# A change to a kernel

A Trainium2 kernel in Tile for eight cores. Each change is traced through the code before it is run; then its result is given, and at the end why.

## The inputs

From the reference program:

~~~python
D_MODEL = 1024
BATCH = 1
SEQ = 2048
DEPTH = 1
CHUNK = 64
NORM_EPS = 1e-6
ATT_HEADS = 8
ATT_HEAD_DIM = 64
ATT_WIDTH = ATT_HEADS * ATT_HEAD_DIM
LEFT_CHUNKS = 8
BAND_CHUNKS = LEFT_CHUNKS + 1
MAX_REL_DIST = 256
N_REL = 2 * MAX_REL_DIST + 1
MLSTM_HEADS = 4
MLSTM_HEAD_DIM = 128
MLSTM_WIDTH = MLSTM_HEADS * MLSTM_HEAD_DIM
CONV_WIDTH = 4
D_FF = 4 * D_MODEL
IN_SIZES = (ATT_WIDTH, ATT_WIDTH, ATT_WIDTH,
            MLSTM_WIDTH, MLSTM_WIDTH, MLSTM_WIDTH, MLSTM_WIDTH,
            MLSTM_HEADS, MLSTM_HEADS,
            D_MODEL, D_MODEL)
D_IN = 3 * ATT_WIDTH + 4 * MLSTM_WIDTH + 2 * MLSTM_HEADS + 2 * D_MODEL
kernel_name = "hybrid_gated_chunkattn_mlstm_block"
_drawn_inputs = setup_float32
def setup_float32(seed: int = 0) -> dict:
    key = jax.random.key(0)
    ks = jax.random.split(key, 16)
    f32 = jnp.float32
    nrm = lambda k, shape, scale: jax.random.normal(k, shape, f32) * scale
    return {
        "x": nrm(ks[0], (BATCH, SEQ, D_MODEL), 1.0),
        "mix_norm_g": 1.0 + nrm(ks[1], (DEPTH, D_MODEL), 0.02),
        "w_in": nrm(ks[2], (DEPTH, D_MODEL, D_IN), D_MODEL ** -0.5),
        "conv_w": nrm(ks[3], (DEPTH, CONV_WIDTH, 2 * MLSTM_WIDTH), CONV_WIDTH ** -0.5),
        "conv_b": nrm(ks[4], (DEPTH, 2 * MLSTM_WIDTH), 0.01),
        "b_igate": nrm(ks[5], (DEPTH, MLSTM_HEADS), 0.1),
        "b_fgate": 3.0 + 3.0 * jax.random.uniform(ks[6], (DEPTH, MLSTM_HEADS), f32),
        "rel_bias": nrm(ks[7], (DEPTH, ATT_HEADS, N_REL), 0.2),
        "mh_norm_g": 1.0 + nrm(ks[8], (DEPTH, MLSTM_WIDTH), 0.02),
        "w_att_proj": nrm(ks[9], (DEPTH, ATT_WIDTH, D_MODEL), ATT_WIDTH ** -0.5),
        "w_mlstm_proj": nrm(ks[10], (DEPTH, MLSTM_WIDTH, D_MODEL), MLSTM_WIDTH ** -0.5),
        "w_out": nrm(ks[11], (DEPTH, D_MODEL, D_MODEL), D_MODEL ** -0.5),
        "ffn_norm_g": 1.0 + nrm(ks[12], (DEPTH, D_MODEL), 0.02),
        "w_up": nrm(ks[13], (DEPTH, D_MODEL, D_FF), D_MODEL ** -0.5),
        "w_down": nrm(ks[14], (DEPTH, D_FF, D_MODEL), D_FF ** -0.5),
        "final_norm_g": 1.0 + nrm(ks[15], (D_MODEL,), 0.02),
    }
def setup_float32(seed=0):
    import zlib
    import numpy as np
    out = dict(_drawn_inputs(seed))
    spreads = {}
    factors = {'mix_norm_g': 4.739,
     'conv_b': 64.0,
     'b_igate': 200.0,
     'rel_bias': 6.763,
     'mh_norm_g': 78.421,
     'ffn_norm_g': 11.096,
     'final_norm_g': 22.894}
    for name, (base, spread) in spreads.items():
        noise = np.random.default_rng([zlib.crc32(name.encode()), seed]).standard_normal(out[name].shape)
        drawn = base * np.exp(spread * noise) if base else spread * noise
        out[name] = __import__('jax').numpy.asarray(drawn.astype(out[name].dtype))
    for name, factor in factors.items():
        out[name] = (out[name] * factor).astype(out[name].dtype)
    return out
def setup_inputs():
    return {k: jnp.asarray(v).astype(jnp.bfloat16) for k, v in setup_float32(0).items()}
~~~

## The kernel

This version passes the check below. Parts that the changes do not touch are left out, as marked.

~~~python
import math
import numpy as np
import concourse.bass as bass
from concourse import mybir
from concourse.libnrt import CoreAddress
from concourse.replica_groups import get_dma_mask_from_physical, logical_to_physical_core_id
F32 = mybir.dt.float32
BF16 = mybir.dt.bfloat16
ACT = mybir.ActivationFunctionType
ALU = mybir.AluOpType
AX = mybir.AxisListType
ENG = mybir.EngineType
GROUPS = [list(range(8))]
# ... lines 14 to 20 stand in the diff
    dst = logical_to_physical_core_id(l - l % 8 + rank, arm.node_id_4)
    a = CoreAddress.from_physical(dst)
    mask = get_dma_mask_from_physical(src, dst)
    return dict(pid=a.pnc, routing_id=a.rid, dma_engine_mask=mask), bin(mask).count("1")
def arrivals(arm, rank):
    l = arm.logical
    dst = logical_to_physical_core_id(l, arm.node_id_4)
    src = logical_to_physical_core_id(l - l % 8 + rank, arm.node_id_4)
    return bin(get_dma_mask_from_physical(src, dst)).count("1")
def kernel(tc, ins, outs):
    nc = tc.nc
    pools = []
    def open_pool(cm):
        p = cm.__enter__()
        pools.append(cm)
        return p
    def close_pool():
        pools.pop().__exit__(None, None, None)
# ... lines 39 to 46 stand in the diff
    dram = open_pool(tc.tile_pool(name="dram", bufs=1, space=bass.MemoryType.DRAM))
    mid = open_pool(tc.sbuf_pool(name="mid", bufs=1))
    work = open_pool(tc.sbuf_pool(name="work", bufs=2))
    rt = np.zeros((8, 24), np.float32)
    for r in range(8):
        rt[r, 0:8] = [0.0 if q < r else NEG for q in range(8)]
        rt[r, 8:16] = [1.0 if q < r else 0.0 for q in range(8)]
        rt[r, 16] = 0.0 if r == 0 else 1.0
        rt[r, 17] = NEG if r < 2 else 0.0
        rt[r, 18] = NEG if r < 1 else 0.0
    rtab = nc.inline_tensor(rt, name="rank_mask")
    ct = np.zeros((P, 4, P), np.float32)
    ct[:, 0, :] = np.eye(P)
    ct[:, 1, :] = np.eye(P)[::-1]
# ... lines 61 to 124 stand in the diff
    nc.vector.tensor_copy(out=idb[:], in_=idf)
    lnsc = math.log(1.0 / math.sqrt(128.0))
# ... lines 127 to 133 stand in the diff
    xn = mid.tile([P, 2, 1024], BF16, name="xn", tag="Q")
    xnT = act.tile([P, 8, 260], BF16, name="xnT")
    parT = const.tile([P, 60], F32, name="parT")
    jks = mid.tile([P, 2, 1032], BF16, name="jks", tag="N")
# ... lines 138 to 148 stand in the diff
            nc.tensor.transpose(tp[:, k, :], xn[:, i, k * P:(k + 1) * P], idb[:])
        o = slice(3 + i * P, 3 + (i + 1) * P)
# ... lines 151 to 167 stand in the diff
                             start=(k == 0), stop=(k == 7))
        return ps
    def tokM(wt, i, ps):
        for k in range(8):
# ... lines 172 to 184 stand in the diff
    nc.gpsimd.tensor_copy(out=gbc[:], in_=gbr[:])
    parh = const.tile([P, 40], F32, name="parh")
    nc.gpsimd.tensor_scalar(out=parh[:], in0=parT[:, 8:48], scalar1=0.5, scalar2=None, op0=ALU.mult)
# ... lines 188 to 209 stand in the diff
    av(0)
    for f in range(4):
        ps = featT(wk, f, 256, 3, mm())
        nc.vector.tensor_copy(out=kvs[:, f * 256:(f + 1) * 256], in_=ps[:, 0:256])
    av(1)
    band(0)
    band(1)
    for arm in tc.SwitchCoreId([ENG.Pool]):
        r = arm.logical % 8
        for d in (1, 2):
            rt_, _ = route(arm, (r + d) % 8)
            cc_kv.remote_dma(halo[:, 2 - d, :], kvs[:], remote_sem=cc_kv.sems[d - 1], **rt_)
        for d in (1, 2):
            cc_kv.wait_inc(cc_kv.sems[d - 1], arrivals(arm, (r - d) % 8), acquire=[halo[:, 2 - d, :]])
    kv_cm.__exit__(None, None, None)
    stall = mid.tile([P, 8, 532], BF16, name="stall")
    st_cm = tc.collective(replica_groups=GROUPS, shared_outs=[stall[:]], sems=1, stream="st")
    cc_st = st_cm.__enter__()
# ... lines 228 to 235 stand in the diff
    fr = mid.tile([4, 256], F32, name="fr")
# ... lines 237 to 259 stand in the diff
    conv = []
    def u_conv(wt, f, F):
        ps = featT(wt, f, 259, 0, mm())
        nc.scalar.copy(out=raw[:, F, 0:259], in_=ps[:, 0:259])
        cv = work.tile([P, 256], F32, name="cv", tag="cv", bufs=4)
        def center():
            nc.scalar.activation(out=cv[:], in_=ps[:, 3:259], func=ACT.Identity, scale=cwh[:, 3, F:F + 1], bias=cbh[:, F:F + 1])
        t0 = work.tile([P, 2, 256], F32, name="t0", tag="t0", bufs=3)
        for j in range(2):
            nc.gpsimd.tensor_tensor(out=t0[:, j, :], in0=raw[:, F, j:j + 256], in1=cwh[:, j, F:F + 1].to_broadcast([P, 256]), op=ALU.mult)
        nc.gpsimd.tensor_tensor(out=t0[:, 0, :], in0=t0[:, 0, :], in1=t0[:, 1, :], op=ALU.add)
        def taps():
            nc.vector.scalar_tensor_tensor(out=cv[:], in0=raw[:, F, 2:258], scalar=cwh[:, 2, F:F + 1], in1=cv[:],
                                           op0=ALU.mult, op1=ALU.add)
            nc.vector.tensor_add(out=cv[:], in0=cv[:], in1=t0[:, 0, :])
        def silu():
            th = work.tile([P, 256], F32, name="th", tag="th", bufs=2)
# ... lines 277 to 281 left out
    def half_tok(wt, i, c):
        ps = mm()
        for k in range(8):
            nc.tensor.matmul(ps[:, 0:256], lhsT=xnT[:, k, 3 + i * P:3 + (i + 1) * P], rhs=wt[:, k, c * 256:(c + 1) * 256],
                             start=(k == 0), stop=(k == 7))
        return ps
    def u_mv(i, c):
        ps = half_tok(wmv, i, c)
        nc.scalar.copy(out=v1[:, i, 2 * c:2 * c + 2, 0:128], in_=ps[:, 0:256].rearrange("p (h d) -> p h d", h=2))
    def u_mo(i, c):
        ps = half_tok(wmo, i, c)
        sl = so[:, i, c * 256:(c + 1) * 256]
        nc.scalar.activation(out=sl, in_=ps[:, 0:256], func=ACT.Tanh, scale=0.5)
        later.append(lambda: nc.vector.tensor_scalar(out=sl, in0=sl, scalar1=1.0, scalar2=None, op0=ALU.add))
    gw = {}
    def u_gate(b, f):
        if f % 4 == 0:
# ... lines 299 to 319 stand in the diff
        t = st_[p]
        s_t, mx = t["s"][hh], t["mx"]
        nc.vector.tensor_tensor_reduce(out=s_t[:, 0:640], in0=s_t[:, 0:640], in1=bq[i][:, 2 * f + hh, :], scale=1.0, scalar=-3.0e38,
                                       op0=ALU.add, op1=ALU.max, accum_out=mx[:, 0, hh:hh + 1])
        nc.vector.tensor_scalar(out=mx[:, 1, hh:hh + 1], in0=mx[:, 0, hh:hh + 1], scalar1=-1.0, scalar2=None, op0=ALU.mult)
    def a_exp(p, hh):
        t = st_[p]
        s_t, mx = t["s"][hh], t["mx"]
        pe = work.tile([P, 640], BF16, name="pe", tag="pe", bufs=4)
        nc.scalar.activation(out=pe[:], in_=s_t[:, 0:640], func=ACT.Exp, bias=mx[:, 1, hh:hh + 1], accum_out=mx[:, 2, hh:hh + 1])
        t["pe"][hh] = pe
    def a_tr(p, hh):
        t = st_[p]
        pt = ps1.tile([P, 5, P], BF16, name="pt", tag="pt", bufs=1)
        for n in range(5):
            nc.tensor.transpose(pt[:, n, :], t["pe"][hh][:, n * P:(n + 1) * P], idb[:])
        t["pt"] = pt
# ... lines 337 to 343 stand in the diff
        t["pT"][hh] = pT
    def a_pv(p):
        i, f = divmod(p, 4)
        t = st_.pop(p)
        mx = t["mx"]
        o_t = mm("o")
        for hh in range(2):
            h = 2 * f + hh
            for n in range(5):
                g = n + i
                b, half = (halo[:, g // 2, :], g % 2) if g < 4 else (kvs[:, :], g - 4)
                vv = b[:, 1024 + half * 512 + h * 64:1024 + half * 512 + (h + 1) * 64]
                nc.tensor.matmul(o_t[:, hh * 64:(hh + 1) * 64], lhsT=t["pT"][hh][:, n, :], rhs=vv, start=(n == 0), stop=(n == 4))
        nc.vector.reciprocal(out=mx[:, 3, :], in_=mx[:, 2, :])
        nc.vector.tensor_tensor(out=on[i][:, f * P:(f + 1) * P].rearrange("p (a d) -> p a d", a=2),
                                in0=o_t[:, 0:P].rearrange("p (a d) -> p a d", a=2),
                                in1=mx[:, 3, :].unsqueeze(2).to_broadcast([P, 2, 64]), op=ALU.mult)
    def att_out(i):
        at = mm("at")
        for f in range(4):
            nc.tensor.matmul(at[:, f * P:(f + 1) * P], lhsT=on[i][:, f * P:(f + 1) * P], rhs=jb[:], start=True, stop=True)
        nc.scalar.copy(out=attT[:, :, i * P:(i + 1) * P], in_=at[:].rearrange("p (f t) -> p f t", f=4))
    def conv_turn():
        todo = conv[:]
        conv.clear()
        for taps, silu in todo:
            taps()
        for taps, silu in todo:
            silu()
# ... lines 373 to 379 stand in the diff
        a_tr(p, 0)
        if n < 8:
# ... lines 382 to 407 stand in the diff
    nbm = mid.tile([P, 4, 2, P], F32, name="nbm")
    col = const.tile([P, 2, 3, 4], F32, name="col")
    acol = const.tile([P, 2, 4], F32, name="acol")
    wcol = const.tile([P, 2, 4], F32, name="wcol")
    def gate_scan():
        nc.vector.scalar_tensor_tensor(out=fr[:], in0=fr[:], scalar=0.0, in1=ab[:], op0=ALU.min, op1=ALU.subtract)
        nc.vector.tensor_tensor_scan(out=R[:, 2, :], data0=onesr[:], data1=fr[:], initial=0.0, op0=ALU.mult, op1=ALU.add)
        nc.vector.tensor_sub(out=R[:, 0, :], in0=gs[0:4, :], in1=R[:, 2, :])
        nc.vector.tensor_tensor_scan(out=R[:, 1, :], data0=onesr[:], data1=R[:, 0, :], initial=-3.0e38, op0=ALU.mult, op1=ALU.max)
        nc.vector.tensor_scalar(out=R[:, 3, :], in0=R[:, 1, :], scalar1=-1.0, scalar2=None, op0=ALU.mult)
        gd = dram.tile([4, 512], F32, name="gd")
        nc.sync.dma_start(out=gd[:], in_=R[:, 2:4, :].rearrange("p a b -> p (a b)"))
        gda = gd[:]
        nc.sync.dma_start(out=nbB[:], in_=bass.AP(tensor=gda.tensor, offset=gda.offset + 256, ap=[[0, P], [512, 4], [1, 256]]))
        nc.sync.dma_start(out=ends[:].rearrange("p h a -> p (h a)"), in_=bass.AP(tensor=gda.tensor, offset=gda.offset + 255, ap=[[0, P], [256, 8]]))
    jb = const.tile([P, P], BF16, name="jb")
# ... lines 424 to 444 left out
    def state_k():
        for i in range(2):
            nc.vector.tensor_tensor(out=wv1[:, i, :, :], in0=v1[:, i, :, :],
                                    in1=wcol[:, i, :].unsqueeze(2).to_broadcast([P, 4, 129]), op=ALU.mult)
            tpk = mm("tpk", BF16)
            for h in range(4):
                nc.tensor.transpose(tpk[:, h * P:(h + 1) * P], qc[:, 4 + h, i * P:(i + 1) * P], idb[:])
            nc.scalar.copy(out=kM[:, i, :], in_=tpk[:, 0:512])
    def state_send():
        for hp in range(2):
            ps = mm()
            for hh in range(2):
                h = hp * 2 + hh
                for i in range(2):
                    nc.tensor.matmul(ps[:, hh * 129:(hh + 1) * 129], lhsT=kM[:, i, h * P:(h + 1) * P], rhs=wv1[:, i, h, :],
                                     start=(i == 0), stop=(i == 1))
            nc.vector.tensor_copy(out=stt_[:, hp * 258:(hp + 1) * 258], in_=ps[:, 0:258])
        inc = cc_st.remote_dma_broadcast_einops(stall[:], stt_[:], remote_sem=cc_st.sems[0], repeat="R p f -> S p R f")
        cc_st.wait_inc(cc_st.sems[0], inc, acquire=[stall[:]])
        st_cm.__exit__(None, None, None)
# ... lines 465 to 469 left out
    def combine():
# ... lines 471 to 495 left out
    def combine_high():
        nc.scalar.activation(out=wr[:, 0:7, :], in_=wr[:, 0:7, :], func=ACT.Exp)
        nc.scalar.activation(out=tsc[:], in_=tsc[:], func=ACT.Exp, scale=-1.0)
        g = nc.gpsimd
        for r in range(7):
            src = stall[:, r, 258:516].rearrange("p (h c) -> p h c", h=2)
            wb = wr[:, r, 2:4].unsqueeze(2).to_broadcast([P, 2, 129])
            g.tensor_tensor(out=cab[:, 1 if r else 0, 2:4, :], in0=src, in1=wb, op=ALU.mult)
            if r:
                g.tensor_tensor(out=cin[:, 2:4, :] if r == 6 else cab[:, 0, 2:4, :], in0=cab[:, 0, 2:4, :], in1=cab[:, 1, 2:4, :], op=ALU.add)
    def combine_low():
        for h in range(2):
            c = cab[:, 0, h, :]
            nc.vector.tensor_scalar(out=c, in0=stall[:, 0, h * 129:(h + 1) * 129], scalar1=wr[:, 0, h:h + 1], scalar2=None, op0=ALU.mult)
            for r in range(1, 7):
                nc.vector.scalar_tensor_tensor(out=cin[:, h, :] if r == 6 else c, in0=stall[:, r, h * 129:(h + 1) * 129],
                                               scalar=wr[:, r, h:h + 1], in1=c, op0=ALU.mult, op1=ALU.add)
    def mlstm_intra(h):
        dd = work.tile([P, 3, P], BF16, name="dd", tag="dd")
        nc.scalar.activation(out=dd[:, 0, :], in_=nbm[:, h, 0, :], func=ACT.Exp, bias=acol[:, 0, h:h + 1])
        nc.scalar.activation(out=dd[:, 1, :], in_=nbB[:, h, P:2 * P], func=ACT.Exp, bias=acol[:, 0, h:h + 1])
        nc.scalar.activation(out=dd[:, 2, :], in_=nbm[:, h, 1, :], func=ACT.Exp, bias=acol[:, 1, h:h + 1])
        sT = mm("sT")
        nc.tensor.matmul(sT[:, 0:256], lhsT=qc[:, 4 + h, 0:128], rhs=qc[:, h, :], start=True, stop=True)
        nc.tensor.matmul(sT[:, 256:384], lhsT=qc[:, 4 + h, 128:256], rhs=qc[:, h, 128:256], start=True, stop=True)
        pm = work.tile([P, 3, P], BF16, name="pm", tag="pm")
        nc.vector.tensor_tensor(out=pm[:], in0=sT[:, 0:384].rearrange("p (a b) -> p a b", a=3), in1=dd[:], op=ALU.mult)
        def out():
            nm_ = mm("nm")
            nc.tensor.matmul(nm_[:, 0:129], lhsT=pm[:, 0, :], rhs=v1[:, 0, h, :], start=True, stop=True)
            nc.tensor.matmul(nm_[:, 129:258], lhsT=pm[:, 1, :], rhs=v1[:, 0, h, :], start=True, stop=False)
            nc.tensor.matmul(nm_[:, 129:258], lhsT=pm[:, 2, :], rhs=v1[:, 1, h, :], start=False, stop=True)
# ... lines 528 to 534 stand in the diff
    def mlstm_inter(i):
        for hp in range(2):
            ps = mm("qc_")
            for hh in range(2):
                h = hp * 2 + hh
                nc.tensor.matmul(ps[:, hh * 129:(hh + 1) * 129], lhsT=qc[:, h, i * P:(i + 1) * P], rhs=cin[:, h, :], start=True, stop=True)
            for hh in range(2):
                h = hp * 2 + hh
                nc.vector.scalar_tensor_tensor(out=hs[:, i, h, :], in0=ps[:, hh * 129:(hh + 1) * 129], scalar=tsc[:, 0, i, h:h + 1],
                                               in1=numl[:, i, h, :], op0=ALU.mult, op1=ALU.add)
                jk = work.tile([P, P], BF16, name="jk2", tag="jk2")
                nc.scalar.activation(out=jk[:], in_=hs[:, i, h, 0:128], func=ACT.Square, accum_out=dn[:, 0, i, h:h + 1])
    def mlstm_norm(i):
        hso = work.tile([P, 512], F32, name="hso", tag="hso", bufs=1)
# ... lines 549 to 555 left out
        nc.vector.tensor_scalar(out=d0, in0=d0, scalar1=1.0 / 128, scalar2=1e-6, op0=ALU.mult, op1=ALU.add)
        rsqrt(dn[:, 2, i, :], d0, 4)
# ... lines 558 to 560 left out
        for h in range(4):
            nc.vector.tensor_scalar(out=ml[:, i, h * P:(h + 1) * P], in0=hso[:, h * P:(h + 1) * P], scalar1=dn[:, 3, i, h:h + 1],
                                    scalar2=None, op0=ALU.mult)
    def mlstm_tr(i):
        tpm = mm("tpm", BF16)
        for h in range(4):
# ... lines 567 to 636 stand in the diff
    close_pool()
    close_pool()
    late = open_pool(tc.sbuf_pool(name="late", bufs=1))
    wlate = open_pool(tc.sbuf_pool(name="wlate", bufs=7))
    work = open_pool(tc.sbuf_pool(name="work3", bufs=2))
    ps3 = open_pool(tc.psum_pool(name="ps3", bufs=1))
    wsrc[0] = wlate
    def m3(nm="m3", dt=F32):
        return ps3.tile([P, 512 if dt == F32 else 1024], dt, name=nm, tag="m3", bufs=5)
# ... lines 646 to 656 stand in the diff
    x2T = late.tile([P, 8, 256], BF16, name="x2T")
    s2 = const.tile([P, 2], F32, name="s2")
    def wout(i, c):
        ps = m3()
        for k in range(8):
            nc.tensor.matmul(ps[:], lhsT=yT[:, k, i * P:(i + 1) * P], rhs=wo[k // 4][:, k % 4, c * 512:(c + 1) * 512],
                             start=(k == 0), stop=(k == 7))
        sl = slice(c * 512, (c + 1) * 512)
        nc.vector.scalar_tensor_tensor(out=x2b[:, i, sl], in0=ps[:], scalar=0.5, in1=xt[:, i, sl], op0=ALU.mult, op1=ALU.add)
        nc.vector.scalar_tensor_tensor(out=x2[:, i, sl], in0=ps[:], scalar=0.5, in1=xt[:, i, sl], op0=ALU.mult, op1=ALU.add)
    def x2_transpose(i, c):
        tp = m3("tp", BF16)[:, 0:512].rearrange("p (k t) -> p k t", k=4)
        for k in range(4):
            nc.tensor.transpose(tp[:, k, :], x2b[:, i, c * 512 + k * P:c * 512 + (k + 1) * P], idb[:])
        nc.vector.tensor_tensor(out=x2T[:, c * 4:(c + 1) * 4, i * P:(i + 1) * P], in0=tp,
                                in1=fgT[:, c * 4:(c + 1) * 4].unsqueeze(2).to_broadcast([P, 4, P]), op=ALU.mult)
# ... lines 673 to 680 left out
    def up(wt, j, f, t0, t1):
        ps = m3()
# ... lines 683 to 711 left out
        wsrc[0] = wlate if j < 5 else wpool
# ... lines 713 to 726 left out
    def send(j, src, n, stores):
        dst = late.tile([P, 8, n], BF16, name=f"oall{j}")
        with tc.collective(replica_groups=GROUPS, shared_outs=[dst[:]], sems=1, stream=f"o{j}") as cc:
            for arm in tc.SwitchCoreId([ENG.Pool]):
                r = arm.logical % 8
                if r:
                    rt_, _ = route(arm, 0)
                    cc.remote_dma(dst[:, r, :], src, remote_sem=cc.sems[0], **rt_)
# ... lines 735 to 794 left out
~~~

## The check

Each version is built for the chip and then run in the instruction-level simulator with its race detector on. The run must end, and the outputs must be finite and agree with the reference within bounds. A version can fail by a data race, a semaphore race, a deadlock, NaN or inf, wrong values, a read of memory that it has not written, or a refusal by the build. The simulator fills memory that was never written with NaN and refuses most reads of bytes that still belong to an earlier tile. Tile gives a tile its slot at its first write; tiles of one tag take their slots in the order in which the code first writes them, while other ready work may be reordered; a deadlock over slots is found when the kernel is built.

## Change 1, to the kernel above

~~~diff
--- before.py
+++ after.py
@@ -14,7 +14,7 @@
 NEG = -1.0e30
 P = 128
 def input_shard_spec():
-    return {}
+    return {"x": (None, ("core_a", "core_b", "hbm"), None)}
 def route(arm, rank):
     l = arm.logical
     src = logical_to_physical_core_id(l, arm.node_id_4)
@@ -39,8 +39,6 @@
     x_d = ins["x"]
     wi = ins["w_in"][0, :, :]
     out_d = outs[0]
-    pid = nc.partition_id()
-    spid = nc.sync.partition_id()
     const = open_pool(tc.sbuf_pool(name="const", bufs=1))
     act = open_pool(tc.sbuf_pool(name="act", bufs=1))
     wpool = open_pool(tc.sbuf_pool(name="wpool", bufs=4))
@@ -61,64 +59,88 @@
     ct[:, 2, :] = np.where(np.arange(P)[None, :] >= np.arange(P)[:, None], 0.0, NEG)
     ct[:, 3, :] = (np.arange(P)[None, :] % 64 == np.arange(P)[:, None] % 64) / 1024.0
     ctt = nc.inline_tensor(ct.reshape(P, 4 * P), name="consts")
+    idt = nc.inline_tensor(np.eye(P).astype(np.float32), name="ident")
     regA = tc.manual_schedule()
     regA.__enter__()
-    kvs = mid.tile([P, 2048], BF16, name="kvs")
-    halo = mid.tile([P, 2, 2048], BF16, name="halo")
+    kvs = mid.tile([P, 2072], BF16, name="kvs")
+    halo = mid.tile([P, 2, 2072], BF16, name="halo")
     kv_cm = tc.collective(replica_groups=GROUPS, shared_outs=[halo[:]], sems=2, stream="kv")
     cc_kv = kv_cm.__enter__()
     warm = const.tile([P, 1], F32, name="warm")
     nc.vector.memset(warm[:], 0.0)
-    nc.scalar.activation(out=warm[:], in_=warm[:], func=ACT.Exp)
     xt = act.tile([P, 2, 1024], BF16, name="xt")
-    for i in range(2):
-        nc.sync.dma_start(out=xt[:, i, :], in_=x_d[0, bass.ds(pid * 256 + i * P, P), :])
+    nc.sync.dma_start(out=xt[:, 0, :], in_=x_d[0, 0:P, :])
+    nc.scalar.dma_start(out=xt[:, 1, :], in_=x_d[0, P:2 * P, :])
     ctab = const.tile([P, 4, P], F32, name="ctab")
-    nc.scalar.dma_start(out=ctab[:].rearrange("p a b -> p (a b)"), in_=ctt[:, :])
+    rb = const.tile([8, 513], BF16, name="rb")
+    nc.scalar.dma_start(out=rb[:], in_=ins["rel_bias"][0, :, :])
+    nc.scalar.dma_start(out=ctab[:, 0, :], in_=idt[:, :])
     par = const.tile([48, P], BF16, name="par")
     par2 = const.tile([12, P], BF16, name="par2")
     nc.scalar.dma_start(out=par[0:8, :], in_=ins["mix_norm_g"][0, :].rearrange("(k p) -> k p", p=P))
     nc.scalar.dma_start(out=par[8:40, :], in_=ins["conv_w"][0, :, :].flatten().rearrange("(k p) -> k p", p=P))
     nc.scalar.dma_start(out=par[40:48, :], in_=ins["conv_b"][0, :].rearrange("(k p) -> k p", p=P))
+    nc.scalar.activation(out=warm[:], in_=warm[:], func=ACT.Exp)
     offs = dict(aq=0, ak=512, av=1024, mq=1536, mk=2048, mv=2560, mo=3072, gate=3584, ga=3592, gm=4616)
     wsrc = [wpool]
-    def load_cols(src, c0, nm, after=None):
+    def load_cols(src, c0, nm, after=None, parts=1):
         t = wsrc[0].tile([P, 8, 512], BF16, name=nm, tag="w")
-        d = nc.sync.dma_start(out=t[:], in_=src[:, c0:c0 + 512].rearrange("(k p) c -> p k c", p=P))
-        if after is not None:
-            tc.add_manual_dep(d.ins, after.ins.name, mybir.DependencyInfo(mybir.DependencyClass.Sync, mybir.DependencyReason.DATA),
-                              reason="behind the send of k and v")
+        n = 8 // parts
+        for q in range(parts):
+            d = nc.sync.dma_start(out=t[:, q * n:(q + 1) * n, :], in_=src[q * n * P:(q + 1) * n * P, c0:c0 + 512].rearrange("(k p) c -> p k c", p=P))
+            if after is not None:
+                behind(d, after)
         return t
+    def behind(d, after):
+        tc.add_manual_dep(d.ins, after.ins.name, mybir.DependencyInfo(mybir.DependencyClass.Sync, mybir.DependencyReason.DATA),
+                          reason="behind the send of k and v")
     def load_rows(src, r0, nm):
         t = wsrc[0].tile([P, 4, 1024], BF16, name=nm, tag="w")
         nc.sync.dma_start(out=t[:], in_=src[r0:r0 + 512, :].rearrange("(k p) c -> p k c", p=P))
         return t
-    wv = load_cols(wi, offs["av"], "wv")
-    wk = load_cols(wi, offs["ak"], "wk")
-    xhs = mid.tile([P, 2, 1024], BF16, name="xhs", tag="H")
-    xh = xhs[0:3, 0, :]
-    prev = ((pid + 7) % 8) * 256 + 253
-    nc.sync.dma_start(out=xh, in_=x_d[0, bass.ds(prev, 3), :])
-    rm = const.tile([P, 24], F32, name="rm")
-    nc.sync.dma_start(out=par2[0:4, :], in_=ins["mh_norm_g"][0, :].rearrange("(k p) -> k p", p=P))
-    nc.sync.dma_start(out=par2[4:12, :], in_=ins["ffn_norm_g"][0, :].rearrange("(k p) -> k p", p=P))
-    nc.sync.dma_start(out=rm[:], in_=rtab[bass.ds(pid, 1), :].to_broadcast([P, 24]))
+    wv = load_cols(wi, offs["av"], "wv", parts=2)
     mhalf = const.tile([P, 8], F32, name="mhalf")
     nc.gpsimd.memset(mhalf[:], -0.5)
+    rv = const.tile([8, 768], BF16, name="rv")
+    nc.gpsimd.tensor_copy(out=rv[:, 0:384], in_=rb[:, 512:513].to_broadcast([8, 384]))
+    nc.gpsimd.tensor_copy(out=rv[:, 383:767], in_=rb[:, 129:513][:, ::-1])
+    nc.gpsimd.tensor_copy(out=rv[:, 767:768], in_=rb[:, 129:130])
     gbr = const.tile([36, 1], BF16, name="gbr")
     nc.gpsimd.memset(gbr[:], 0.0)
     wgp = const.tile([P, 8, 36], BF16, name="wgp")
     nc.gpsimd.memset(wgp[:], 0.0)
     onesr = const.tile([4, 256], F32, name="onesr")
     nc.gpsimd.memset(onesr[:], 1.0)
-    rb = const.tile([8, 513], BF16, name="rb")
-    nc.gpsimd.dma_start(out=rb[:], in_=ins["rel_bias"][0, :, :])
-    rv = const.tile([8, 768], BF16, name="rv")
-    nc.gpsimd.tensor_copy(out=rv[:, 0:384], in_=rb[:, 512:513].to_broadcast([8, 384]))
-    nc.gpsimd.tensor_copy(out=rv[:, 383:767], in_=rb[:, 129:513][:, ::-1])
-    nc.gpsimd.tensor_copy(out=rv[:, 767:768], in_=rb[:, 129:130])
+    v1 = mid.tile([P, 2, 4, 129], BF16, name="v1")
+    nc.gpsimd.memset(v1[:, :, :, 128:129], 1.0)
+    bq = [mid.tile([P, 8, 640], BF16, name=f"bq{i}") for i in range(2)]
+    for i in range(2):
+        nc.gpsimd.memset(bq[i][64:128, :, 576:640], NEG)
+        nc.gpsimd.memset(bq[i][0:64, :, 0:64], NEG)
+    rvd = dram.tile([8, 768], BF16, name="rvd")
+    nc.sync.dma_start(out=rvd[:], in_=rv[:])
     wg = const.tile([P, 8, 8], BF16, name="wg")
-    nc.gpsimd.dma_start(out=wg[:], in_=wi[:, 3584:3592].rearrange("(k p) c -> p k c", p=P))
+    wk = load_cols(wi, offs["ak"], "wk")
+    base = rvd[:]
+    cb8 = const.tile([P, 8], BF16, name="cb8")
+    nc.sync.dma_start(out=bq[1][:, :, 256:576], in_=bass.AP(tensor=base.tensor, offset=base.offset + 256, ap=[[1, P], [768, 8], [1, 320]]))
+    nc.sync.dma_start(out=bq[1][0:64, :, 576:640], in_=bass.AP(tensor=base.tensor, offset=base.offset + 576, ap=[[1, 64], [768, 8], [1, 64]]))
+    nc.sync.dma_start(out=cb8[:], in_=bass.AP(tensor=base.tensor, offset=base.offset, ap=[[0, P], [768, 8]]))
+    rm = const.tile([P, 24], F32, name="rm")
+    spid = nc.sync.partition_id()
+    nc.sync.dma_start(out=rm[:], in_=rtab[bass.ds(spid, 1), :].to_broadcast([P, 24]))
+    nc.sync.dma_start(out=wg[:], in_=wi[:, 3584:3592].rearrange("(k p) c -> p k c", p=P))
+    nc.sync.dma_start(out=gbr[0:4, :], in_=ins["b_igate"][0, :].unsqueeze(1))
+    nc.sync.dma_start(out=gbr[32:36, :], in_=ins["b_fgate"][0, :].unsqueeze(1))
+    wq = load_cols(wi, offs["aq"], "wq")
+    wmk = wsrc[0].tile([P, 8, 512], BF16, name="wmk", tag="w")
+    def load_mk(c):
+        return nc.sync.dma_start(out=wmk[:, :, c * 256:(c + 1) * 256],
+                                 in_=wi[:, offs["mk"] + c * 256:offs["mk"] + (c + 1) * 256].rearrange("(k p) c -> p k c", p=P))
+    load_mk(0)
+    nc.sync.dma_start(out=par2[0:4, :], in_=ins["mh_norm_g"][0, :].rearrange("(k p) -> k p", p=P))
+    nc.sync.dma_start(out=par2[4:12, :], in_=ins["ffn_norm_g"][0, :].rearrange("(k p) -> k p", p=P))
+    nc.sync.dma_start(out=ctab[:, 1:4, :].rearrange("p a b -> p (a b)"), in_=ctt[:, P:4 * P])
     idf = ctab[:, 0, :]
     cmask = ctab[:, 2, :]
     idb = const.tile([P, P], BF16, name="idb")
@@ -127,7 +149,14 @@
     def rsqrt(out, in_, n, np_=P):
         nc.gpsimd.tensor_tensor(out=out, in0=in_, in1=mhalf[0:np_, 0:n], op=ALU.pow)
     ps1 = open_pool(tc.psum_pool(name="ps1", bufs=1))
+    S = ps1.tile([P, 2048], F32, name="S")
+    turn = [0, False]
     def mm(nm="mm", dt=F32):
+        turn[0] += 1
+        if turn[1] and turn[0] % 2:
+            b = turn[0] // 2 % 4
+            t = S[:, b * 512:(b + 1) * 512]
+            return t if dt == F32 else t.bitcast(dt)
         return ps1.tile([P, 512 if dt == F32 else 1024], dt, name=nm, tag="mm", bufs=3)
     ss = const.tile([P, 2], F32, name="ss")
     rstd = const.tile([P, 2], F32, name="rstd")
@@ -138,11 +167,6 @@
     gT = parT[:, 0:8]
     mgT = parT[:, 48:52]
     fgT = parT[:, 52:60]
-    def norm_scale(i):
-        nc.vector.tensor_scalar(out=ss[:, i:i + 1], in0=ss[:, i:i + 1], scalar1=1.0 / 1024, scalar2=1e-6,
-                                op0=ALU.mult, op1=ALU.add)
-        rsqrt(rstd[:, i:i + 1], ss[:, i:i + 1], 1)
-        nc.vector.tensor_scalar(out=xn[:, i, :], in0=xt[:, i, :], scalar1=rstd[:, i:i + 1], scalar2=None, op0=ALU.mult)
     def norm_transpose(i):
         tp = mm("tp", BF16)[:].rearrange("p (k c) -> p k c", k=8)
         for k in range(8):
@@ -151,17 +175,18 @@
         nc.vector.tensor_tensor(out=xnT[:, 0:5, o], in0=tp[:, 0:5, :], in1=gT[:, 0:5].unsqueeze(2).to_broadcast([P, 5, P]), op=ALU.mult)
         for k in range(5, 8):
             nc.scalar.activation(out=xnT[:, k, o], in_=tp[:, k, :], func=ACT.Copy, scale=gT[:, k:k + 1])
-    for i in range(2):
-        nc.scalar.activation(out=jks[:, i, 0:1024], in_=xt[:, i, :], func=ACT.Square, accum_out=ss[:, i:i + 1])
+    nc.scalar.activation(out=jks[:, 0, 0:1024], in_=xt[:, 0, :], func=ACT.Square, accum_out=ss[:, 0:1])
+    nc.vector.tensor_tensor_reduce(out=jks[:, 1, 0:1024], in0=xt[:, 1, :], in1=xt[:, 1, :], scale=1.0, scalar=0.0,
+                                   op0=ALU.mult, op1=ALU.add, accum_out=ss[:, 1:2])
     pp = mm("pp", BF16)
     nc.tensor.transpose(pp[:, 0:48], par[:], idb[0:48, 0:48])
+    nc.vector.tensor_scalar(out=ss[:], in0=ss[:], scalar1=1.0 / 1024, scalar2=1e-6, op0=ALU.mult, op1=ALU.add)
+    rsqrt(rstd[:], ss[:], 2)
     nc.vector.tensor_copy(out=parT[:, 0:48], in_=pp[:, 0:48])
-    norm_scale(0)
-    norm_scale(1)
+    for i in range(2):
+        nc.vector.tensor_scalar(out=xn[:, i, :], in0=xt[:, i, :], scalar1=rstd[:, i:i + 1], scalar2=None, op0=ALU.mult)
     norm_transpose(0)
     norm_transpose(1)
-    nc.gpsimd.dma_start(out=gbr[0:4, :], in_=ins["b_igate"][0, :].unsqueeze(1))
-    nc.gpsimd.dma_start(out=gbr[32:36, :], in_=ins["b_fgate"][0, :].unsqueeze(1))
     def featT(wt, f, n, c0, ps):
         for k in range(8):
             nc.tensor.matmul(ps[:, 0:n], lhsT=wt[:, k, f * P:(f + 1) * P], rhs=xnT[:, k, c0:c0 + n],
@@ -172,13 +197,7 @@
             nc.tensor.matmul(ps[:, 0:512], lhsT=xnT[:, k, 3 + i * P:3 + (i + 1) * P], rhs=wt[:, k, :],
                              start=(k == 0), stop=(k == 7))
         return ps
-    sh = const.tile([3, 2], F32, name="sh")
-    xnh = xhs[0:3, 1, :]
-    nc.scalar.activation(out=jks[0:3, 0, 0:1024], in_=xh, func=ACT.Square, accum_out=sh[:, 0:1])
-    nc.vector.tensor_scalar(out=sh[:, 0:1], in0=sh[:, 0:1], scalar1=1.0 / 1024, scalar2=1e-6, op0=ALU.mult, op1=ALU.add)
-    rsqrt(sh[:, 1:2], sh[:, 0:1], 1, 3)
-    nc.vector.tensor_mul(out=sh[:, 1:2], in0=sh[:, 1:2], in1=rm[0:3, 16:17])
-    nc.vector.tensor_scalar(out=xnh, in0=xh, scalar1=sh[:, 1:2], scalar2=None, op0=ALU.mult)
+    nc.gpsimd.tensor_copy(out=kvs[:, 2048:2072].rearrange("p (k c) -> p k c", c=3), in_=xnT[:, :, 256:259])
     nc.gpsimd.tensor_copy(out=wgp[:, :, 0:4], in_=wg[:, :, 0:4])
     nc.gpsimd.tensor_copy(out=wgp[:, :, 32:36], in_=wg[:, :, 4:8])
     gbc = const.tile([36, 1], F32, name="gbc")
@@ -188,22 +207,20 @@
     cwh = parh[:, 0:32].rearrange("p (j k) -> p j k", j=4)
     cbh = parh[:, 32:40]
     mgh = const.tile([P, 4], F32, name="mgh")
-    wq = load_cols(wi, offs["aq"], "wq")
-    rvd = dram.tile([8, 768], BF16, name="rvd")
-    nc.sync.dma_start(out=rvd[:], in_=rv[:])
-    base = rvd[:]
-    toep = bass.AP(tensor=base.tensor, offset=base.offset + 256, ap=[[1, P], [768, 8], [1, 384]])
-    bq = [mid.tile([P, 8, 640], BF16, name=f"bq{i}") for i in range(2)]
-    cb8 = const.tile([P, 8], BF16, name="cb8")
-    nc.sync.dma_start(out=bq[1][:, :, 256:640], in_=toep)
-    nc.sync.dma_start(out=cb8[:], in_=bass.AP(tensor=base.tensor, offset=base.offset, ap=[[0, P], [768, 8]]))
     def band(i):
-        segs = ((0, 256, 17), (256, 512, 18), (512, 640, 19)) if i == 0 else ((0, 128, 17), (128, 256, 18), (256, 384, 18))
-        for (c0, c1, m) in segs:
-            src = cb8[:].unsqueeze(2).to_broadcast([P, 8, c1 - c0]) if c1 <= 256 else bq[1][:, :, c0:c1]
-            nc.vector.tensor_scalar(out=bq[i][:, :, c0:c1], in0=src, scalar1=rm[:, m:m + 1], scalar2=None, op0=ALU.add)
-        nc.vector.memset(bq[i][64:128, :, 576:640], NEG)
-        nc.vector.memset(bq[i][0:64, :, 0:64], NEG)
+        def seg(p0, p1, c0, c1, m):
+            src = cb8[p0:p1, :].unsqueeze(2).to_broadcast([p1 - p0, 8, c1 - c0]) if c1 <= 256 else bq[1][p0:p1, :, c0:c1]
+            nc.vector.tensor_scalar(out=bq[i][p0:p1, :, c0:c1], in0=src, scalar1=rm[p0:p1, m:m + 1], scalar2=None, op0=ALU.add)
+        seg(64, P, 0, 64, 17)
+        if i == 0:
+            seg(0, P, 64, 256, 17)
+            seg(0, P, 256, 512, 18)
+            nc.vector.tensor_copy(out=bq[0][:, :, 512:576], in_=bq[1][:, :, 512:576])
+            nc.vector.tensor_copy(out=bq[0][0:64, :, 576:640], in_=bq[1][0:64, :, 576:640])
+        else:
+            seg(0, P, 64, 128, 17)
+            seg(0, P, 128, 256, 18)
+            seg(0, P, 256, 384, 18)
     def av(i):
         ps = tokM(wv, i, mm())
         nc.scalar.copy(out=kvs[:, 1024 + i * 512:1024 + (i + 1) * 512], in_=ps[:])
@@ -228,8 +245,8 @@
     gps = mm("gps")
     for k in range(8):
         gmm = nc.tensor.matmul(gps[0:36, 0:256], lhsT=wgp[:, k, :], rhs=xnT[:, k, 3:259], start=(k == 0), stop=(k == 7))
-    wmk = load_cols(wi, offs["mk"], "wmk", after=gmm)
-    wmv = load_cols(wi, offs["mv"], "wmv")
+    behind(load_mk(1), gmm)
+    wmv = load_cols(wi, offs["mv"], "wmv", after=gmm)
     wmq = load_cols(wi, offs["mq"], "wmq")
     gs = mid.tile([36, 256], F32, name="gs")
     nc.vector.tensor_scalar(out=gs[:], in0=gps[0:36, 0:256], scalar1=gbc[:], scalar2=None, op0=ALU.add)
@@ -237,23 +254,21 @@
     nc.vector.tensor_copy(out=fr[:], in_=gs[32:36, :])
     ab = mid.tile([4, 256], F32, name="ab")
     nc.vector.scalar_tensor_tensor(out=ab[:], in0=fr[:], scalar=-1.0, in1=fr[:], op0=ALU.mult, op1=ALU.max)
+    nc.scalar.activation(out=ab[:], in_=ab[:], func=ACT.Exp, scale=-1.0)
+    nc.scalar.activation(out=ab[:], in_=ab[:], func=ACT.Ln, bias=1.0)
+    nc.scalar.activation(out=warm[:], in_=warm[:], func=ACT.Exp, scale=0.0)
     qT = mid.tile([P, 4, 256], BF16, name="qT")
     for f in range(4):
         ps = featT(wq, f, 256, 3, mm())
-        nc.scalar.activation(out=qT[:, f, :].rearrange("p (i t) -> p i t", i=2)[:, :, ::-1],
-                             in_=ps[:, 0:256].rearrange("p (i t) -> p i t", i=2), func=ACT.Copy, scale=0.125)
-        if f == 1:
-            nc.scalar.activation(out=ab[:], in_=ab[:], func=ACT.Exp, scale=-1.0)
-            nc.scalar.activation(out=ab[:], in_=ab[:], func=ACT.Ln, bias=1.0)
-    tph = mm("tph", BF16)[:, 0:32].rearrange("p (k c) -> p k c", k=8)
-    for k in range(8):
-        nc.tensor.transpose(tph[:, k, 0:3], xnh[:, k * P:(k + 1) * P], idb[0:3, 0:3])
-    nc.vector.tensor_tensor(out=xnT[:, :, 0:3], in0=tph[:, :, 0:3],
-                            in1=gT.unsqueeze(2).to_broadcast([P, 8, 3]), op=ALU.mult)
+        qo = qT[:, f, :].rearrange("p (i t) -> p i t", i=2)[:, :, ::-1]
+        qi = ps[:, 0:256].rearrange("p (i t) -> p i t", i=2)
+        if f < 2:
+            nc.vector.tensor_scalar(out=qo, in0=qi, scalar1=0.125, scalar2=None, op0=ALU.mult)
+        else:
+            nc.scalar.activation(out=qo, in_=qi, func=ACT.Copy, scale=0.125)
+    nc.scalar.activation(out=xnT[:, :, 0:3], in_=halo[:, 1, 2048:2072].rearrange("p (k c) -> p k c", c=3), func=ACT.Copy, scale=rm[:, 16:17])
     raw = mid.tile([P, 8, 260], BF16, name="raw", tag="B")
     qc = mid.tile([P, 8, 256], BF16, name="qc", tag="Q")
-    v1 = mid.tile([P, 2, 4, 129], BF16, name="v1")
-    nc.gpsimd.memset(v1[:, :, :, 128:129], 1.0)
     so = mid.tile([P, 2, 512], BF16, name="so")
     tg = [act.tile([P, 8, 256], BF16, name=f"tg{b}") for b in range(2)]
     later = []
@@ -299,21 +314,25 @@
             gw[b] = load_cols(wi, (offs["ga"], offs["gm"])[b] + (f // 4) * 512, f"wg{b}{f // 4}")
         ps = featT(gw[b], f % 4, 256, 3, mm())
         nc.scalar.activation(out=tg[b][:, f, :], in_=ps[:, 0:256], func=ACT.Tanh, scale=0.5)
-    attT = act.tile([P, 4, 256], BF16, name="attT")
+    attT = mid.tile([P, 4, 256], BF16, name="attT")
     on = [mid.tile([P, 512], BF16, name=f"on{i}") for i in range(2)]
     st_ = {}
     def a_scores(p):
         i, f = divmod(p, 4)
-        s_t = [ps1.tile([P, 1024], F32, name=f"s{hh}", tag="s", bufs=2) for hh in range(2)]
+        slot = [(2 * p + hh) % 3 for hh in range(2)]
+        s_t = [S[:, 640 * t:640 * (t + 1)] for t in slot]
         if i == 0:
-            runs = [(512, 640, kvs[:, :], 0), (0, 256, halo[:, 0, :], 0), (256, 512, halo[:, 1, :], 0)]
+            src = [(halo[:, 0, :], 0, 0, 2), (halo[:, 1, :], 0, 2, 4), (kvs[:, :], 0, 4, 5)]
         else:
-            runs = [(384, 512, kvs[:, :], 0), (512, 640, kvs[:, :], 128), (0, 128, halo[:, 0, :], 128), (128, 384, halo[:, 1, :], 0)]
-        for (c0, c1, src, o) in runs:
-            for hh in range(2):
-                p0 = hh * 64
-                nc.tensor.matmul(s_t[hh][:, c0:c1], lhsT=qT[p0:p0 + 64, f, i * P:(i + 1) * P],
-                                 rhs=src[p0:p0 + 64, f * 256 + o:f * 256 + o + (c1 - c0)], start=True, stop=True)
+            src = [(halo[:, 0, :], 128, 0, 1), (halo[:, 1, :], 0, 1, 3), (kvs[:, :], 0, 3, 5)]
+        for (t, o, b0, b1) in src:
+            cuts = sorted({b0, b1} | {4 - q for q in slot if b0 < 4 - q < b1})
+            for c0, c1 in zip(cuts[:-1], cuts[1:]):
+                for hh in range(2):
+                    p0 = hh * 64
+                    a = f * 256 + o + (c0 - b0) * P
+                    nc.tensor.matmul(s_t[hh][:, c0 * P:c1 * P], lhsT=qT[p0:p0 + 64, f, i * P:(i + 1) * P],
+                                     rhs=t[p0:p0 + 64, a:a + (c1 - c0) * P], start=True, stop=True)
         st_[p] = dict(s=s_t, mx=work.tile([P, 4, 2], F32, name="mx", tag="mx", bufs=3), pe=[None, None], pT=[None, None])
     def a_max(p, hh):
         i, f = divmod(p, 4)
@@ -337,7 +356,7 @@
     def a_cp(p, hh):
         t = st_[p]
         pT = work.tile([P, 5, P], BF16, name="pT", tag="pT", bufs=3)
-        if hh == 0:
+        if hh == 0 or p >= 5:
             nc.vector.tensor_copy(out=pT[:], in_=t["pt"][:])
         else:
             nc.scalar.copy(out=pT[:], in_=t["pt"][:])
@@ -373,7 +392,7 @@
         for fn in later:
             fn()
         later.clear()
-    def att_step(p, u1=None, u2=None):
+    def att_step(p, u1, u2, u3):
         n = p + 1
         if n < 8:
             a_scores(n)
@@ -382,26 +401,26 @@
             a_max(n, 0)
             a_exp(n, 0)
         a_cp(p, 0)
-        c1 = u1() if u1 else None
+        before = conv[:]
+        conv.clear()
+        c1 = u1()
+        if c1:
+            c1()
         if n < 8:
             a_max(n, 1)
-        old = conv[:-1] if c1 else conv[:]
-        new = conv[-1:] if c1 else []
+        u2()
         a_tr(p, 1)
         a_cp(p, 1)
         if n < 8:
             a_exp(n, 1)
-        if c1:
-            c1()
-        conv[:] = old
+        began = conv[:]
+        conv[:] = before
         conv_turn()
-        conv[:] = new
-        c2 = u2() if u2 else None
-        if c2:
-            c2()
+        conv[:] = began
+        u3()
         a_pv(p)
     R = mid.tile([P, 1032], F32, name="R", tag="R")[0:4, 0:1024].rearrange("p (a b) -> p a b", a=4)
-    nbB = mid.tile([P, 4, 256], F32, name="nbB", tag="H")
+    nbB = mid.tile([P, 4, 256], F32, name="nbB")
     ends = const.tile([P, 4, 2], F32, name="ends")
     stt_ = mid.tile([P, 532], BF16, name="stt_")
     sts = stt_[:, 516:532].bitcast(F32)
@@ -528,7 +547,7 @@
             for i in range(2):
                 nc.scalar.activation(out=numl[:, i, h, :], in_=nm_[:, i * 129:(i + 1) * 129], func=ACT.Copy, scale=tsc[:, 1, i, h:h + 1])
         return out
-    mlT = mid.tile([P, 4, 256], BF16, name="mlT")
+    mlT = act.tile([P, 4, 256], BF16, name="mlT")
     dn = const.tile([P, 4, 2, 4], F32, name="dn")
     hs = mid.tile([P, 2, 4, 129], F32, name="hs", tag="B")
     ml = mid.tile([P, 2, 512], BF16, name="ml", tag="kM")
@@ -567,70 +586,61 @@
             nc.tensor.transpose(tpm[:, h * P:(h + 1) * P], ml[:, i, h * P:(h + 1) * P], idb[:])
         nc.vector.tensor_tensor(out=mlT[:, :, i * P:(i + 1) * P], in0=tpm[:, 0:512].rearrange("p (h t) -> p h t", h=4),
                                 in1=mgh[:].unsqueeze(2).to_broadcast([P, 4, P]), op=ALU.mult)
-    gu = [lambda b=b, f=f: u_gate(b, f) for b in (1, 0) for f in range(8)]
+    gu = [lambda b=b, f=f: u_gate(b, f) for b in (0, 1) for f in range(8)]
     gi = iter(gu)
     def g(n=1):
         for _ in range(n):
             next(gi)()
+    def u_none():
+        pass
+    gate_scan()
+    u_conv(wmk, 0, 4)()
+    u_conv(wmk, 1, 5)()
     a_scores(0)
     for hh in range(2):
         a_max(0, hh)
         a_exp(0, hh)
-    gate_scan()
-    c = u_conv(wmk, 0, 4)
-    c()
-    att_step(0, lambda: u_conv(wmk, 1, 5), lambda: u_conv(wmk, 2, 6))
     wmo = load_cols(wi, offs["mo"], "wmo")
-    att_step(1, lambda: u_conv(wmk, 3, 7), lambda: u_mv(0, 0))
+    att_step(0, lambda: u_conv(wmk, 2, 6), lambda: u_mv(0, 0), lambda: u_mv(0, 1))
     gate_cols()
-    att_step(2, lambda: u_mv(0, 1), lambda: u_mv(1, 0))
+    att_step(1, lambda: u_conv(wmk, 3, 7), lambda: u_mv(1, 0), lambda: u_mv(1, 1))
     gate_w()
-    att_step(3, lambda: u_conv(wmq, 0, 0), lambda: u_mv(1, 1))
+    att_step(2, lambda: u_conv(wmq, 0, 0), lambda: u_mo(0, 0), lambda: u_mo(0, 1))
+    state_k()
+    att_step(3, lambda: u_conv(wmq, 1, 1), lambda: u_mo(1, 0), lambda: u_mo(1, 1))
+    state_send()
+    att_step(4, lambda: u_conv(wmq, 2, 2), g, g)
     att_out(0)
-    att_step(4, lambda: u_conv(wmq, 1, 1), state_k)
-    state_send()
-    att_step(5, lambda: u_conv(wmq, 2, 2), lambda: u_mo(0, 0))
-    att_step(6, lambda: u_conv(wmq, 3, 3), lambda: u_mo(0, 1))
-    att_step(7, lambda: u_mo(1, 0), lambda: u_mo(1, 1))
-    conv_turn()
-    g(2)
-    combine()
-    combine_high()
-    o0 = mlstm_intra(0)
+    att_step(5, lambda: u_conv(wmq, 3, 3), g, g)
+    outs_ = []
+    att_step(6, g, g, lambda: (g(), combine(), combine_high()))
+    outs_.append(mlstm_intra(0))
+    att_step(7, g, lambda: (g(), combine_low(), outs_.append(mlstm_intra(1))), g)
+    turn[1] = True
+    outs_.append(mlstm_intra(2))
+    outs_.append(mlstm_intra(3))
+    g()
+    for o in outs_:
+        o()
     att_out(1)
     g()
-    o1 = mlstm_intra(1)
-    combine_low()
-    g()
-    o0()
-    g()
-    o2 = mlstm_intra(2)
-    o1()
-    g()
-    o3 = mlstm_intra(3)
-    o2()
-    g()
-    o3()
-    g()
     mlstm_inter(0)
+    mlstm_inter(1)
     g()
     mlstm_norm(0)
-    mlstm_inter(1)
-    g(2)
     mlstm_norm(1)
-    g(2)
-    mlstm_tr(0)
     g(3)
-    mlstm_tr(1)
+    wa = load_rows(ins["w_att_proj"][0, :, :], 0, "wa")
     wm = load_rows(ins["w_mlstm_proj"][0, :, :], 0, "wm")
-    wa = load_rows(ins["w_att_proj"][0, :, :], 0, "wa")
     y2T = act.tile([P, 8, 256], BF16, name="y2T")
     yT = act.tile([P, 8, 256], BF16, name="yT")
     for f in range(8):
-        pm_ = mm("pm_")
+        if f in (4, 6):
+            mlstm_tr(f // 2 - 2)
+        pa = mm("pa")
         for k in range(4):
-            nc.tensor.matmul(pm_[:, 0:256], lhsT=wm[:, k, f * P:(f + 1) * P], rhs=mlT[:, k, :], start=(k == 0), stop=(k == 3))
-        nc.vector.scalar_tensor_tensor(out=y2T[:, f, :], in0=tg[1][:, f, :], scalar=1.0, in1=pm_[:, 0:256], op0=ALU.add, op1=ALU.mult)
+            nc.tensor.matmul(pa[:, 0:256], lhsT=wa[:, k, f * P:(f + 1) * P], rhs=attT[:, k, :], start=(k == 0), stop=(k == 3))
+        nc.vector.scalar_tensor_tensor(out=y2T[:, f, :], in0=tg[0][:, f, :], scalar=1.0, in1=pa[:, 0:256], op0=ALU.add, op1=ALU.mult)
     wo = [load_rows(ins["w_out"][0, :, :], 512 * r, f"wo{r}") for r in range(2)]
     regA.__exit__(None, None, None)
     close_pool()
@@ -646,11 +656,11 @@
     regC = tc.manual_schedule(engines={ENG.PE})
     regC.__enter__()
     for f in range(8):
-        pa = m3("pa")
+        pm_ = m3("pm_")
         for k in range(4):
-            nc.tensor.matmul(pa[:, 0:256], lhsT=wa[:, k, f * P:(f + 1) * P], rhs=attT[:, k, :], start=(k == 0), stop=(k == 3))
+            nc.tensor.matmul(pm_[:, 0:256], lhsT=wm[:, k, f * P:(f + 1) * P], rhs=mlT[:, k, :], start=(k == 0), stop=(k == 3))
         y1 = work.tile([P, 256], BF16, name="y1", tag="y1", bufs=3)
-        nc.vector.scalar_tensor_tensor(out=y1[:], in0=tg[0][:, f, :], scalar=1.0, in1=pa[:, 0:256], op0=ALU.add, op1=ALU.mult)
+        nc.vector.scalar_tensor_tensor(out=y1[:], in0=tg[1][:, f, :], scalar=1.0, in1=pm_[:, 0:256], op0=ALU.add, op1=ALU.mult)
         nc.vector.tensor_add(out=yT[:, f, :], in0=y1[:], in1=y2T[:, f, :])
     x2 = late.tile([P, 2, 1024], F32, name="x2")
     x2b = late.tile([P, 2, 1024], BF16, name="x2b", tag="xb")
~~~

### Trace

**Step 1, the hunks in order.**
- `x` is sharded over the cores, and `pid` and the early `spid` go.
- `kvs` and `halo` widen to 2072 columns; `xt` loads from the shard on two queues; `rb`, `ctab[:, 0]` and `par` load on the scalar queue.
- `wv` loads in two parts. `rv`, `v1` ones, the `bq` memsets, `rvd`, `wk`, band loads, `rm`, `wg`, `gbr`, `wq`, half of `wmk`, `par2` and `ctab[:, 1:4]` are reordered.
- PSUM: one `S` tile of 2048 F32; `mm` alternates onto it once `turn[1]` is set.
- Norm: one square goes to `tensor_tensor_reduce`, one `rsqrt` covers two columns, and the `xhs` path goes.
- `kvs[:, 2048:2072]` carries the convolution halo; `band` works by segments.
- `wmk` second half and `wmv` wait on `gmm`; `Exp`/`Ln` on `ab` move up; `xnT[:, :, 0:3]` comes from `halo`.
- `attT` goes to `mid`, `mlT` to `act`; `nbB` loses tag `H`.
- Scores use three 640-column slots; `att_step` takes three units; the tail order changes; `wa` is used before `wm`.

**Step 2, the shard.** `x_d[0, 0:P, :]` and `x_d[0, P:2 * P, :]` are rows 0–255 of a 2048/8 = 256-row shard. Whether the axis order of the spec matches `arm.logical % 8` is not printed; nothing contradicts it. No printed line still uses `pid`, and `rm` uses the `spid` defined just above it.

**Step 3, first loads.** Does every reader have a writer? `rv` reads `rb`, loaded on scalar. `idb` copies `idf = ctab[:, 0, :]`, loaded from `idt`. `ctab[:, 1:4, :]` comes from `ctt[:, P:4 * P]`, 384 columns on both sides. `gbr` and `wgp` are zeroed on Pool before their later writers. `rvd` is stored before the three loads that read it.

**Step 4, band coverage.** The table element is 256 + p + c. The second load starts at column 576, which is 256 + 320 = 576, as its offset says; its largest index is 576 + 63 + 63 = 702 < 768. In `bq[1]`, columns 0–63 are memset on partitions 0–63 and `seg` on 64–127; 64–256 are `seg`; 256–576 loaded; 576–640 loaded on 0–63 and memset on 64–127. In `bq[0]`, 64–512 are `seg`, 512–576 copied, and 576–640 copied below and memset above. The dropped mask column 19 is zero in `rt`. `band(0)` reads `bq[1]` before `band(1)` adds in place. Every byte has a writer, and operands start in equal quadrants.

**Step 5, norm.** `mhalf[0:128, 0:2]` is memset and matches `rstd`. The reduce has two bf16 SBUF inputs and an F32 `accum_out`, and the accumulation itself is F32. Legal as printed.

**Step 6, the convolution halo.** `xnT[:, :, 256:259]` holds tokens 253–255, since data starts at column 3. 8 × 3 = 24 columns fill 2048–2071. Keys fill 0–1023 and values 1024–2047, so the 2072-column send is fully written. The send with d = 1 lands in `halo[:, 1, :]`; `wait_inc` acquires it before ACT writes `xnT[:, :, 0:3]`. Rank 0 gets rank 7's finite data times `rm[:, 16]` = 0. The old path scaled by the same flag and the same `gT`. Values agree.

**Step 7, PSUM space and slots.** `S` is 8 KiB, 4 banks; `mm` 3; `pt` 1280 bytes, 1: eight in all. Slots start at columns 0, 640 and 1280; bank edges 512, 1024 and 1536 are local blocks 4, 3 and 2, which is `4 - q`. So each matmul stays in one bank.
Slots by pair: p=0 (0,1), p=1 (2,0), p=2 (1,2), p=7 (2,0). `a_scores(n)` follows both `a_exp` of p in code, so a reused slot's readers precede it. All score matmuls have `start=True, stop=True`, so a cleared bit costs no partial sum.

**Step 8, row tiles in one bank.** Do the two heads, on partitions 0–63 and 64–127, write one bank at once? The Trainium skill's PSUM page says writes from different row tiles may not share a bank at the same time, and Tile gives only queue order there.
p=0: halo0 gives hh0 columns 0–256 (bank 0), hh1 640–896 (bank 1). Then hh0 256–384 (bank 0), hh1 896–1024 (bank 1); hh0 384–512 (bank 0), hh1 1024–1152 (bank 2); hh0 512–640 (bank 1), hh1 1152–1280 (bank 2).
Bank 1 is shared. Between hh1's last write of it and hh0's first stands hh1 to bank 2, on the same row tile as the former.
p=2: hh1 1280–1536 (bank 2), hh0 896–1024 (bank 1), hh1 1536–1664 (bank 3), then hh0 1024–1152 (bank 2). Again an hh1 matmul stands between.
p=5: hh1's last bank 2 write is 1408–1536; hh0 896–1024 and hh1 1536–1664 follow, then hh0 1024–1280. p=6: hh1 768–1024 in bank 1, hh0 384–512, hh1 1024–1152, then hh0 512–640. p=3 repeats p=0; p=1, 4 and 7 share no bank.
The TensorE page says matmuls start and end in program order, so hh0 starts no earlier than the second hh1, which follows the first through the same rows. A detector that orders only within a row tile could still object. This stays the main doubt.

**Step 9, weight slots.** First writes: wv, wk, wq, wmk; wmv and wmq take the slots of wv and wk, wmo wq's. The gates then need wmk (last read in step 1), wmv (step 1), wmq (step 5) and wmo (step 3). Gate calls number 2+2+3+3+1+1+1+3 = 16. `wa`, `wm`, `wo0` and `wo1` take the four gate slots, whose readers are past. `wpool` stays open for `wm` in region C. No cycle.

**Step 10, `att_step` and convolution.** Two centers run first; step 0 adds F6 and then turns F4 and F5. `t0` has three slots, exactly F4, F5 and F6. F7 is turned in step 2, before `state_k`; F3, started in step 5, is turned in step 6, before `mlstm_intra(0)`. `so` is finished by step 4's `conv_turn`. The return value of `u_conv` stands on left-out lines; `c1()` was already its use.

**Step 11, `pm` with two slots.** All four `mlstm_intra` precede the first `o()`. DVE's third `pm` write waits on PE's `outs_[0]`. Does PE need that DVE write first? PE runs sT2, sT3, one gate, then nm0. Of these, the ring tiles take slots of sT1 and the gate tile after it; their readers are pm write 1 and a tanh, both ahead. The others use fresh `S` banks. ACT's `dd` 2 and 3 need pm writes 0 and 1 only. So out0 runs, frees pm0, and DVE goes on; out1 frees pm1 likewise. Under per-engine code order there is no cycle, though this is tight.

**Step 12, `S` as `mm`.** `turn[1]` is set after step 7, when scores for p=7 have been read by `a_exp`. A bitcast bank gives 1024 bf16 columns, as the ring tile did. Each bank holds sequential groups, so no `start` clears an open sum.

**Step 13, tail and space.** `attT` is read only before `mid` closes; `mlT`, read in region C, is now in `act`, of the same size. `nbB` replaces the 4 KiB of tag `H`, and 144 bytes are added. `mlstm_tr` at f=4 and f=6 fills `mlT` before region C. `tg[0]` pairs with `pa`, `tg[1]` with `pm_`, as before. Some tags of the combine tiles are left out; the relative order of their visible uses is kept.

**Step 14, forecast.** No certain fault was found. The riskiest new access is two row tiles sharing a score bank; it closes on `cuts` together with `kvs` placed last, which puts an hh1 matmul between. Next is the `pm` ring, closed by PE reaching `o()` without the blocked DVE write. The forecast is a pass, with a bank conflict as the likeliest failure.

Verdict before the run: it passes the check (chance of passing: 66 in 100).

### Result

The version deadlocked.

~~~text
concourse.bass_interp.DeadlockException: Deadlock detected!
Tile wo0_3549 (needed by I-3550, InstDMACopy from kernel.py::99) is waiting for a slot of tag 'w' of pool 'wpool' (bufs=4); all of that tag's slots are held by wa_3488, wg10_3256, wg11_3420, wm_3490.
Tile pm_3329 (needed by I-3330, InstTensorTensor from kernel.py::541) is waiting for a slot of tag 'pm' (without tag= or offset=, a tile's tag is its name) of pool 'work' (bufs=2); all of that tag's slots are held by pm_3236, pm_3289.
If the tiles on a line above must be live at the same time, raise bufs= for their tag or give some of them another tag.
Core 0, ins I-3338, InstTensorTensor from kernel.py::541 deadlocked waiting for instruction I-3330, InstTensorTensor from kernel.py::541 to start in instruction I-3338
Core 0, ins I-3349, InstMatmult from kernel.py::544 deadlocked waiting for instruction I-3338, InstTensorTensor from kernel.py::541 to complete in instruction I-3349
Core 0, ins I-3350, InstMatmult from kernel.py::545 deadlocked waiting for instruction I-3338, InstTensorTensor from kernel.py::541 to complete in instruction I-3350
Core 0, ins I-3350, InstMatmult from kernel.py::545 deadlocked waiting for instruction I-3349, InstMatmult from kernel.py::544 to start in instruction I-3350
Core 0, ins I-3351, InstMatmult from kernel.py::546 deadlocked waiting for instruction I-3338, InstTensorTensor from kernel.py::541 to complete in instruction I-3351
Core 0, ins I-3351, InstMatmult from kernel.py::546 deadlocked waiting for instruction I-3350, InstMatmult from kernel.py::545 to start in instruction I-3351
Core 0, ins I-3351, InstMatmult from kernel.py::546 deadlocked waiting for instruction I-3349, InstMatmult from kernel.py::544 to start in instruction I-3351
Core 0, ins I-3352, InstActivation from kernel.py::548 deadlocked waiting for instruction I-3349, InstMatmult from kernel.py::544 to complete in instruction I-3352
[cut]
~~~

## Trying a fix

The tag `pm` has two slots, held by `pm_3236` and `pm_3289` of heads 0 and 1. `pm_3329` of head 2 needs the first, whose readers stand in the first `o()`; the change moved all of those behind `mlstm_intra(3)`. I-3338, head 3's `pm` product, stands behind I-3330 on VectorE. I-3349, the first product of `out`, waits for I-3338, so head 0's slot is never freed. Step 11 missed that edge. By the numbering `sT` of head 3 and `nm_` of head 0 are both views of `S`, in neighbouring banks; the edge likely comes from that shared tile. `wo0_3549` merely waits behind the stalled gates. The message is cut. A repair can emit each slot's readers before its next write; reordering does so without more space.

~~~diff
--- before.py
+++ after.py
@@ -618,8 +618,10 @@
     att_step(7, g, lambda: (g(), combine_low(), outs_.append(mlstm_intra(1))), g)
     turn[1] = True
+    outs_[0]()
     outs_.append(mlstm_intra(2))
+    outs_[1]()
     outs_.append(mlstm_intra(3))
     g()
-    for o in outs_:
+    for o in outs_[2:]:
         o()
     att_out(1)
~~~

Head 0's readers now precede head 2's `pm` write, and head 1's precede head 3's, so every wait of this ring points backwards in the code. No memory is added, and 16 gate calls remain. The alternation of `mm` shifts, but its tiles and banks are still read before their reuse. The build stopped before the run, so a hidden race is possible, above all between the two heads' row tiles in one bank of `S`. A pass is somewhat likelier than not. Chance of passing: 66 in 100.

The patched version failed with a data race.

~~~text
concourse.bass_interp.WorkerRaceCondition: Worker process crashed during simulation: 1 (exit code 1), 2 (exit code 1), 3 (exit code 1), 4 (exit code 1), 5 (exit code 1), 7 (exit code 1), 8 (exit code 1)
Worker 1 raised bass_rust.PsumBankConflict: PSUM bank conflict (core 0): PE WRITE(S_184) and the earlier PE WRITE(S_184) both use PSUM bank 1, partitions 0-31, and nothing orders them: the earlier instruction is PE instruction #250 and engine PE is only synchronized with PE instructions through #210. PSUM collision: two Tensor Engine matmuls from different row tiles (stationary operands at SBUF partitions 64 and 0, tiling mode 64x128) write the same PSUM bank quadrant (partitions 0-127 and 0-127) without ordering. The PE array runs different row tiles of one tiling mode concurrently; on trn2 t [cut]
[cut]
~~~

### A second try, on top of the first

The `pm` deadlock is gone; the bank conflict that it hid now shows, step 8's doubt. Two TensorE matmuls with stationary operands at partitions 64 and 0 write bank 1 of `S`. The earlier is PE #250, while PE is synchronized only through #210. In `a_scores(0)`, likely the pair meant, slots of 640 columns put head 1 at 640–1024, bank 1, and head 0 later at 512–640, also bank 1. The hh1 matmul between them adds queue order, not a wait. Slots that straddle bank edges set it off; pairs 2, 3, 5 and 6 repeat it. The message is cut. Each head needs banks of its own: 640 columns take two, so four banks hold two heads, at 0 and 1024. Both then cut at block 4.

~~~diff
--- before.py
+++ after.py
@@ -320,6 +320,5 @@
     def a_scores(p):
         i, f = divmod(p, 4)
-        slot = [(2 * p + hh) % 3 for hh in range(2)]
-        s_t = [S[:, 640 * t:640 * (t + 1)] for t in slot]
+        s_t = [S[:, 1024 * hh:1024 * hh + 640] for hh in range(2)]
         if i == 0:
             src = [(halo[:, 0, :], 0, 0, 2), (halo[:, 1, :], 0, 2, 4), (kvs[:, :], 0, 4, 5)]
@@ -327,5 +326,5 @@
             src = [(halo[:, 0, :], 128, 0, 1), (halo[:, 1, :], 0, 1, 3), (kvs[:, :], 0, 3, 5)]
         for (t, o, b0, b1) in src:
-            cuts = sorted({b0, b1} | {4 - q for q in slot if b0 < 4 - q < b1})
+            cuts = sorted({b0, b1} | ({4} if b0 < 4 < b1 else set()))
             for c0, c1 in zip(cuts[:-1], cuts[1:]):
                 for hh in range(2):
~~~

Head 0 writes only banks 0 and 1, head 1 only 2 and 3, in every pair, so no bank sees both row tiles. Each matmul stays in one bank, and `S` keeps its size and its later use by `mm`. `a_scores(n)` now waits for both `a_exp` of the pair before, emitted earlier in the code, so no cycle arises. A race in the later parts, the halo or the values could still be hidden, since the run stopped early. Chance of passing: 77 in 100.

The patched version passed the check.

The run confirms that the reordering removes the deadlock and that fixed banks per head remove the conflict; the patched version was not run on a chip. The reason for PE's wait on I-3338 stays unproven. The patch cures both faults. It gives up the three-slot rotation and some deferral of `out`. The printed code shows no other place to mend.

## Why change 1 failed

The first message gives the rule: tiles that must be live together need as many slots. In the kernel before the change, `o0()` came before `mlstm_intra(2)` and `o1()` before `mlstm_intra(3)`, so two slots sufficed.

The second fault has its own rule. The Trainium skill's PSUM page says that different row tiles may not access one bank at the same time, and Tile gives two TensorE accesses to one bank no more than queue order. Before the change each head's scores had a tile of 1024 columns, two whole banks, so the two heads never met in a bank. With slots packed at 640 columns, one head's last blocks can share a bank with the other head's first ones.

On a chip. The build stops while the instructions are being ordered, so no program exists and nothing reaches a chip.

The trace in hindsight. Step 11 went wrong. It asked only whether PE depends on "that DVE write", and rested its answer on "The others use fresh `S` banks". It assumed that a fresh bank leaves nothing to wait for, and never asked whether `nm_` could have to wait for the fourth `pm` write, which reads head 3's `sT`, like `nm_` a slice of the same tile `S`. The code shows that every second `mm` call returns such a slice once `turn[1]` is set, and calls two apart have the same parity: `sT` of head 3, one gate, then `nm_`. A wait of PE on the fourth write is a wait on the third, because DVE runs them in order.

Its count showed that DVE must wait for PE; the deadlock needs PE's wait on DVE as well. Step 14 repeats the error where it has PE "reaching `o()` without the blocked DVE write". Step 9's "No cycle" treated `w` alone; its gate count of 16 holds.

Step 8 found the second fault and argued it away. Its columns and banks hold, but a start in program order behind another hh1 matmul is queue order, not a wait for the first one's write to end. Step 14 ranked this conflict first, and the run after the first patch bore that out.

To carry over. When a change moves the consumers of a ring's tiles behind all their producers, count the live tiles against `bufs`. If the releasing instructions write slices of a shared tile, do not assume they are independent of later producers that read it. When slots are packed across PSUM bank edges, check that no bank quadrant is written from two row tiles of one tiling mode without a wait or an explicit drain between the writes; queue order does not separate them.
